# A change to a kernel

A Trainium2 kernel in raw Bass. Each change is traced through the code before it is run; then its result is given, and at the end why.

## The inputs

From the reference program:

~~~python
D_MODEL = 1024
BATCH = 1
SEQ = 128
DEPTH = 1
DEC_BATCH = 1
DEC_SEQ = 512
PAST_LEN = 128
GRID_W = 64
D_MIX = D_MODEL
D_RWKV = D_MIX // 2
D_HYENA = D_MIX - D_RWKV
RWKV_HEAD = 64
RWKV_HEADS = D_RWKV // RWKV_HEAD
DECAY_LORA = 64
ICLR_LORA = 64
GATE_LORA = 128
HYENA_ORDER = 2
FILTER_BANDS = 8
FILTER_EMB = 1 + 2 * FILTER_BANDS
FILTER_HIDDEN = 64
DECAY_TARGET = 1e-2
FAST_DECAY_PCT = 0.3
SLOW_DECAY_PCT = 1.5
N_KEYS = 128
N_EXPERTS = N_KEYS * N_KEYS
PEER_HEADS = 8
PEER_TOPK = 16
PEER_DKEY = 256
PEER_HALF = PEER_DKEY // 2
PEER_CHUNK = 128
D_IN = 3 * D_RWKV + 3 * D_HYENA
EPS = 1e-6
GN_EPS = 64e-5
kernel_name = 'hymba_rwkv7_hyena_peer_diffusion_step'
~~~

The reference program's inputs, by name, type and shape:

~~~text
x_prompt: float32 [1, 128, 1024]
x_sample: float32 [1, 512, 1024]
state_rwkv: float32 [1, 1, 2, 8, 64, 64]
c: float32 [1, 1024]
c_ctx: float32 [1024]
w_ada: float32 [1, 1024, 6144]
b_ada: float32 [1, 6144]
norm_mix: float32 [1, 1024]
norm_ffn: float32 [1, 1024]
w_in: float32 [1, 1024, 3072]
conv_w: float32 [1, 3, 3072]
w_out: float32 [1, 1024, 1024]
rwkv_w0: float32 [1, 2, 512]
rwkv_w1: float32 [1, 2, 1024, 64]
rwkv_w2: float32 [1, 2, 64, 512]
rwkv_a0: float32 [1, 2, 512]
rwkv_a1: float32 [1, 2, 1024, 64]
rwkv_a2: float32 [1, 2, 64, 512]
rwkv_g1: float32 [1, 1024, 128]
rwkv_g2: float32 [1, 128, 512]
rwkv_k_k: float32 [1, 512]
rwkv_k_a: float32 [1, 512]
rwkv_r_k: float32 [1, 2, 8, 64]
rwkv_ln_w: float32 [1, 512]
rwkv_ln_b: float32 [1, 512]
hy_f_w1: float32 [1, 17, 64]
hy_f_b1: float32 [1, 64]
hy_f_w2: float32 [1, 64, 64]
hy_f_b2: float32 [1, 64]
hy_freq: float32 [1, 2, 64]
hy_f_w3: float32 [1, 64, 2048]
hy_bias: float32 [1, 2, 512]
hy_norm: float32 [1, 512]
peer_wq: float32 [1, 1024, 2048]
peer_keys: float32 [1, 2, 8, 128, 128]
peer_u: float32 [1, 16384, 1024]
peer_v: float32 [1, 16384, 1024]
final_norm: float32 [1024]
~~~

## The kernel

This version passes the check below. Parts that the changes do not touch are left out, as marked.

~~~python
import math
from contextlib import ExitStack
import numpy as np
import concourse.bass as bass
from concourse import mybir
F32 = mybir.dt.float32
U32 = mybir.dt.uint32
ALU = mybir.AluOpType
ACT = mybir.ActivationFunctionType
AX = mybir.AxisListType
P = 128
D = 1024
KD = D // P
LC, LL = 128, 512
T = LC + LL
NT = T // P
NLT = LL // P
HD, HEADS = 64, 8
DR = HD * HEADS
PAIRS = DR // P
CH = 64
GRID = 64
NIN = 6 * DR // P
CONVROW = 80
LEVELS = 6
EXPH, TOPK, NKEY = 8, 16, 128
SLOTS = EXPH * TOPK
EPS, GN_EPS = 1e-6, 64e-5
SQD = math.exp(-0.5)
WBUF = 3
SB = 53200
RWLOADS = 15
UNITS = [(0, 0), (0, 1)] + [u for i in range(NLT) for u in ((1 + i, 0), (NLT - i, 1))]
class Own:
    def __init__(self, eng, chain):
        self.eng, self.chain, self.count, self.last, self.offset, self.passed = eng, chain, {}, None, 0, None
    def do(self, ins, sem=None):
        sem = sem or self.chain
        ins.then_inc(sem, 1)
        self.count[id(sem)] = self.count.get(id(sem), 0) + 1
        self.last = (sem, self.count[id(sem)])
    def settle(self):
        if isinstance(self.offset, int):
            self.eng.wait_ge(self.last[0], self.last[1] + self.offset)
        else:
            self.eng.wait_ge(self.last[0], self.last[1] + self.offset)
            self.eng.sem_inc(self.passed, 1)
RING = 8
GT, ND = 3, 256
ETILES = 128
UB, VB, SBUFS, GRP = 3, 2, 4, 8
QI = 32
GROUPS = ND // GRP
NPART = NKEY // QI
ROWS = (GT - 1) * 2 * SLOTS
CR = 4
def rows_by(i):
    return max(0, min(ROWS, (i - 5) * ROWS // (ETILES - 8)))
def groups_by(i):
    return min(NPART * GROUPS, GROUPS + GROUPS * (i // QI) + min(GROUPS, (i % QI + 1) * 8 // 7))
ROUTE_STEPS = {1: (0, 5), 2: (40, 52)}
FIN_ORDER = (0, 1, 3, 4, 2)
OUT_ORDER = [(t, j) for j in range(2) for t in range(1, NT)]
UNIT_ROWS = {l: 1 for l in range(12)} | {12: 1, 13: 1, 14: 1, 15: 1}
ROUND = 1.5 * 2.0 ** 23
TWO_PI = (6.28125, 2 * math.pi - 6.28125)
PI_IN = 3.1415925
PREP_PE = (1, 3, 7, 8, 9, 10, 11)
PREP_ACT = {0: 1, 1: 1, 4: 1, 5: 2, 6: 1, 8: 1, 9: 2, 10: 1}
PREP_DVE = {0: 2, 3: 2, 4: 3, 5: 2, 6: 1}
def weight_chunks():
    order = [("ada", j) for j in range(4)]
    for j in range(6):
        order += [("in", j)] + [("ada", 4 + 2 * j + i) for i in range(2) if j < 4]
    return order + [("out", j) for j in range(2)] + [("wq", j) for j in range(4)]
def program(nc, a, outs):
    y_prompt, y_sample, new_state = outs
    WCH = weight_chunks()
    slot_of = {w: n % WBUF for n, w in enumerate(WCH)}
    turn_of = {w: n // WBUF for n, w in enumerate(WCH)}
    with ExitStack() as ctx:
        def sem(name):
            return ctx.enter_context(nc.semaphore(name))
        arena = ctx.enter_context(nc.sbuf_tensor("arena", [P, SB], F32))
        ps = ctx.enter_context(nc.psum_tensor("ps", [P, 8, 512], F32))
        def at(off, *shape):
            n = int(np.prod(shape))
            v = arena[:, off:off + n]
            if len(shape) == 2:
                v = v.rearrange("p (a b) -> p a b", b=shape[1])
            elif len(shape) == 3:
                v = v.rearrange("p (a b c) -> p a b c", b=shape[1], c=shape[2])
            elif len(shape) == 4:
                v = v.rearrange("p (a b c d) -> p a b c d", b=shape[1], c=shape[2], d=shape[3])
            return v
        class Region:
            def __init__(self, start, end):
                self.at_, self.end = start, end
            def __call__(self, *shape):
                v = at(self.at_, *shape)
                self.at_ += int(np.prod(shape))
                assert self.at_ <= self.end, (self.at_, self.end)
                return v
# ... lines 104 to 108 left out
        colsB = keep(P)
        csil = keep(2, KD)
        mod = keep(48, 2)
        amp = keep(KD, 2)
        stat = keep(64)
        hv = keep(NT, 3, DR)
        epsc = keep(4)
        w_end = keep.at_
        rw = Region(w_end, SB)
        rkv = rw(NT, 3, DR)
        KK = rw(NT, DR)
        Y = rw(NT, DR)
        yT = at(rw.at_ - 2 * NT * DR, 2, 4, T)
        bon = rw(NT, HEADS)
        tanhT, aloT, gateT = rw(T), rw(T), rw(T)
        vec = {n: rw(DR) for n in ("k_k", "k_a", "ln_w", "ln_b")}
        vec.update({n: rw(2, DR) for n in ("w0", "a0", "r_k")})
        lora1 = at(rw.at_ - 5 * 2 * DR, KD, 3 * P)
        ada_row = at(rw.at_, 2, 512)
        sil = at(rw.at_ + 2 * 512, KD, 32)
        fold = at(rw.at_ + 2 * 512 + KD * 32, 2)
        sc = Region(rw.at_, SB)
        hT_at = hT.offset
        zz = sc(PAIRS, 4, 2, CH)
        two = Region(hv.offset + 3 * DR, hv.offset + NT * 3 * DR)
        tt2 = [sc(PAIRS, 4, P), two(PAIRS, 4, P)]
        wsg, av, pi_, pinv, pex = (sc(DR) for _ in range(5))
        kd2, bt2 = ([sc(DR), two(DR)] for _ in range(2))
        qT = sc(PAIRS, P)
        sc_end = sc.at_
        gblk = sc(2, PAIRS, P)
        hc = sc(2, PAIRS, P)
        st2 = [sc(2, PAIRS, P), two(2, PAIRS, P)]
        lm = two(HEADS, 4, CH)
        sn = sc(2, PAIRS, P)
        pc2 = [sc(PAIRS, 2), sc(PAIRS, 2)]
        hn = sc(4 * HEADS)
        tri = sc(2, 2, P)
        tot = sc(2)
        lmask = sc(2, 3, CH)
        i64 = sc(HD)
        hid = sc(T)
        iota_c = sc(TOPK)
        w2, a2 = (at(hT_at + i * DR, DR) for i in range(2))
        hx = Region(x.offset, x.offset + NT * D)
        fw3_c = hx(4 * DR)
        win_c = hx(DR)
        fctx, ictx = hx(2, P), hx(2, P)
        fw1, fw2 = hx(HD), hx(HD)
        hbias_c = hx(2 * DR)[0:1, :]
        zT = hx(T)
        hs = Region(rw.at_, sc_end)
        harg = hs(3, T)
        gf_c = hs(2, 2, DR)
        yf_c = hs(2, DR)
        htmp_c = hs(2, DR)
        hnorm_c = hs(DR)
        wc = [at(x.offset, KD, 512), at(hT_at + D, KD, 512)]
        xc = at(x.offset + 4 * D, D)
        g2_c = rkv[:, 0, 0, :]
        cs_ = Region(rw.at_, sc_end)
        keyT_c = cs_(2 * EXPH, NKEY)
        keyN_c = cs_(2 * EXPH, NKEY)
# ... lines 172 to 179 left out
        ids_c = ids_c.bitcast(U32)
        sv_c = at(KK.offset, 2 * EXPH, TOPK)
        si_c = at(KK.offset + 2 * EXPH * TOPK, 2 * EXPH, TOPK).bitcast(U32)
        rt = Region(hT_at + D, hT_at + KD * T)
        ts_c, tp_c, ti_c, tj_c = (rt(EXPH, TOPK) for _ in range(4))
# ... lines 185 to 229 left out
        iota16 = tk(TOPK)
# ... lines 231 to 258 left out
        def S(name):
            if name not in s:
                s[name] = sem(name)
            return s[name]
# ... lines 263 to 271 left out
        spill = nc.dram_tensor("x_spill", (P, NT, D), F32, kind="Internal").ap()
        hv_away = nc.dram_tensor("hv_away", (P, NLT, 3, DR), F32, kind="Internal").ap()
        wl = [sem(f"w_loaded{i}") for i in range(WBUF)]
        def w_free(eng, w):
            kind, j = w
            eng.wait_ge(*{"ada": (S("ada_mm"), j + 1), "in": (S("in_mm"), 4 * j + 4),
                          "out": (S("out_mm"), NLT * (j + 1)), "wq": (S("q_mm"), 2 * EXPH + 4 * j + 4)}[kind])
        def w_wait(eng, w):
            eng.wait_ge(wl[slot_of[w]], 16 * (turn_of[w] + 1))
        block = ctx.enter_context(nc.Block())
        @block.sync
        def _(sp):
            sp.dma_start(x[:, 0, :], a["x_prompt"][0]).then_inc(S("ld_x"), 16)
            sp.dma_start(cols, a["rows"][0:128, :]).then_inc(S("ld_small"), 16)
            sp.dma_start(colsB, a["rows"][128:256, :]).then_inc(S("ld_small"), 16)
            sp.dma_start(ident, a["ident"]).then_inc(S("ld_small"), 16)
            sp.dma_start(fold, a["fold"]).then_inc(S("ld_small"), 16)
            sp.dma_start(x[:, 1:NT, :], a["x_sample"][0].rearrange("(t p) d -> p t d", p=P)).then_inc(S("ld_x"), 16)
            src = {"ada": a["w_ada"], "in": a["w_in"], "out": a["w_out"], "wq": a["peer_wq"]}
            for n, (kind, j) in enumerate(WCH):
# ... lines 292 to 295 left out
                        sp.dma_start(lora1[:, :, 64 * d:64 * d + 64], a["rwkv_w1"][0, d].rearrange("(k p) n -> p k n", p=P)).then_inc(S("ld_lora"), 16)
                        sp.dma_start(lora1[:, :, 192 - 64 * d:256 - 64 * d], a["rwkv_a1"][0, d].rearrange("(k p) n -> p k n", p=P)).then_inc(S("ld_lora"), 16)
                    sp.dma_start(lora1[:, :, 256:384], a["rwkv_g1"][0].rearrange("(k p) n -> p k n", p=P)).then_inc(S("ld_lora"), 16)
                if n == 6:
                    sp.wait_ge(S("xn_ok"), 1)
                    for dst, srcv in ((win_c, a["window"][:, 0, :]), (zT[0:17, :], a["zT"]), (fw1[0:17, :], a["hy_f_w1"][0]), (fw2[0:64, :], a["hy_f_w2"][0]),
                                      (fw3_c[0:64, :], a["hy_f_w3"][0]), (fctx, a["fctx"]), (ictx, a["ictx"]),
                                      (hbias_c, a["hy_bias"][0].rearrange("o n -> (o n)").unsqueeze(0))):
                        sp.dma_start(dst, srcv).then_inc(S("ld_hc"), 16)
                if n >= WBUF and n < 18:
                    w_free(sp, WCH[n - WBUF])
                w = src[kind][0, :, 512 * j:512 * j + 512].rearrange("(k p) n -> p k n", p=P)
                sp.dma_start(ring[n % WBUF], w).then_inc(wl[n % WBUF], 16)
            def load_wc(buf, w, j):
                sp.dma_start(wc[buf], w[0, :, 512 * j:512 * j + 512].rearrange("(k p) n -> p k n", p=P)).then_inc(cw[buf], 16)
            sp.wait_ge(S("u_ok"), 6 * NT)
            sp.dma_start(hv_away, hv[:, 1:NT, :, :]).then_inc(S("hv_out"), 16)
            sp.wait_ge(S("ada_T"), 12)
            sp.dma_start(hnorm_c, a["hy_norm"][0].partition_broadcast(P)).then_inc(S("ld_hn"), 16)
            sp.wait_ge(S("lora_mm"), 3)
            ld = S("ld_rw")
            sp.dma_start(iota_c, a["iota16"]).then_inc(ld, 16)
            for nm in ("k_k", "k_a", "ln_w", "ln_b"):
                sp.dma_start(vec[nm], a["rwkv_" + nm][0].partition_broadcast(P)).then_inc(ld, 16)
            for nm in ("w0", "a0"):
                sp.dma_start(vec[nm], a["rwkv_" + nm][0].partition_broadcast(P)).then_inc(ld, 16)
            sp.dma_start(vec["r_k"], a["rwkv_r_k"][0].rearrange("d h j -> d (h j)").partition_broadcast(P)).then_inc(ld, 16)
            sp.dma_start(w2, a["rwkv_w2"][0].rearrange("d k n -> (d k) n")).then_inc(ld, 16)
            for d in range(2):
                sp.dma_start(a2[64 - 64 * d:128 - 64 * d, :], a["rwkv_a2"][0, d]).then_inc(ld, 16)
            sp.dma_start(tri, a["tri"]).then_inc(ld, 16)
            sp.dma_start(tot, a["tot"]).then_inc(ld, 16)
            sp.dma_start(lmask, a["lmask"]).then_inc(ld, 16)
            sp.dma_start(i64, a["i64"]).then_inc(ld, 16)
            sp.wait_ge(S("sn_zero"), 1)
            for d in range(2):
                for h in range(HEADS):
                    i, p = h % 2, h // 2
                    sp.dma_start(sn[64 * i:64 * i + 64, d, p, 64 * i:64 * i + 64], a["state_rwkv"][0, 0, d, h]).then_inc(S("sn_in"), 16)
            load_wc(1, a["w_out"], 1)
            sp.wait_ge(S("yb_ok"), 1)
            load_wc(0, a["w_out"], 0)
            sp.dma_start(xc, a["x_prompt"][0]).then_inc(S("ld_xc"), 16)
            sp.wait_ge(S("sn_ok"), 1)
            for d in range(2):
                for h in range(HEADS):
                    i, p = h % 2, h // 2
                    sp.dma_start(new_state[0, 0, d, h], sn[64 * i:64 * i + 64, d, p, 64 * i:64 * i + 64]).then_inc(S("out_state"), 16)
            sp.wait_ge(S("unit_ok"), 2)
# ... lines 345 to 361 left out
            def load_w(n):
                kind, j = WCH[n]
                sp.dma_start(ring[n % WBUF], src[kind][0, :, 512 * j:512 * j + 512].rearrange("(k p) n -> p k n", p=P)).then_inc(wl[n % WBUF], 16)
# ... lines 365 to 370 left out
            sp.dma_start(itab, a["itab"]).then_inc(S("ld_tab"), 16)
            sp.dma_start(hnorm, a["hy_norm"][0].partition_broadcast(P)).then_inc(S("ld_hn"), 16)
            sp.wait_ge(S("hu_mm"), 2 + 2 * NLT)
            load_w(19)
# ... lines 375 to 379 left out
            sp.dma_start(keyN, a["peer_keys"][0].rearrange("e h k d -> k (e h) d")).then_inc(S("ld_key"), 16)
            sp.dma_start(iota16, a["iota16"]).then_inc(S("ld_io"), 16)
            w_free(sp, WCH[18])
            load_w(21)
# ... lines 384 to 389 left out
            def load_u(i):
                sp.dma_start(us[i % UB], a["uT"][i].rearrange("p (k e) -> p k e", e=P)).then_inc(u_here[i % UB], 16)
            def load_v(i):
                sp.dma_start(vs[i % VB], a["peer_v"][0, P * i:P * i + P, :]).then_inc(v_here[i % VB], 16)
# ... lines 394 to 412 left out
            sp.dma_start(xr, spill).then_inc(S("ld_xr"), 16)
            sp.dma_start(fnorm, a["final_norm"].partition_broadcast(P)).then_inc(S("ld_xr"), 16)
            for n, t in enumerate(FIN_ORDER):
                sp.wait_ge(S("y_ok"), n + 1)
                dst = y_prompt[0] if t == 0 else y_sample[0, P * (t - 1):P * t, :]
                sp.dma_start(dst, yo[:, t, :]).then_inc(S("out_state"), 16)
            sp.wait_ge(S("out_state"), 16 * (16 + NT))
        @block.tensor
        def _(pe):
            pe.wait_ge(S("ld_small"), 64)
            pe.transpose(ps[:, 0, 0:P], cols, ident)
            pe.transpose(ps[:, 0, P:2 * P], colsB, ident).then_inc(S("rows_T"), 1)
            def ada(j):
                w_wait(pe, ("ada", j))
                if j >= 2:
                    pe.wait_ge(S("mod_ok"), j - 1)
                for k in range(KD):
                    r = slice(32 * (k % 4), 32 * (k % 4) + 32)
                    m = pe.matmul(ps[r, 6 + j % 2, :], sil[:, k, :], ring[slot_of["ada", j]][:, k, :], start=(k < 4), stop=(k >= 4),
                                  tile_position=(0, 32 * (k % 4)))
                m.then_inc(S("ada_mm"), 1)
            def ada_cols(j):
                pe.wait_ge(S("ada_row"), j + 1)
                for f in range(4):
                    m = pe.matmul(ps[:, 6 + j % 2, 2 * f:2 * f + 2], ada_row[:, j % 2, P * f:P * f + P], fold, start=True, stop=True)
                m.then_inc(S("ada_T"), 1)
# ... lines 439 to 444 left out
            def norm_T(first):
                pe.wait_ge(S("xn_ok"), first + 1)
                for k in range(KD):
                    n = first * KD + k
                    if n >= 3:
                        pe.wait_ge(S("hT_ok"), n - 2)
                    for t in range(NLT):
                        pe.transpose(ps[:, k % 3, P * t:P * t + P], xn[:, 1 + t, P * k:P * k + P], ident)
                    pe.transpose(ps[:, 3 + k % 3, 0:P], xn[:, 0, P * k:P * k + P], ident).then_inc(S("xT_mm"), 1)
            norm_T(0)
            pe.wait_ge(S("hT_ok"), KD)
            def to_rows(c):
                pe.wait_ge(S("conv_ok"), 4 * c + 4)
                for t in range(NT):
                    i = NT * c + t
                    if i >= 2:
                        pe.wait_ge(S("u_ok"), i - 1)
                    for f in range(4):
                        m = pe.transpose(ps[:, 4 + i % 2, P * f:P * f + P], yT[:, c % 2, f, P * t:P * t + P], ident)
                    m.then_inc(S("uT_mm"), 1)
            for n in range(NIN):
# ... lines 466 to 473 left out
                for k in range(KD):
                    m = pe.matmul(ps[:, 2 + n % 2, 0:LC], w[:, k, P * f:P * f + P], hT[:, k, 0:LC], start=(k == 0), stop=(k == KD - 1))
                m.then_inc(S("in_mm"), 1)
                if f == 3 and c < 4:
                    ada(4 + 2 * c)
# ... lines 479 to 485 left out
            def lora(i, bl, bc):
                for k in range(KD):
                    pe.matmul(ps[:, bl, :], lora1[:, k, P * i:P * i + P], hT[:, k, LC:T], start=(k == 0), stop=(k == KD - 1))
                for k in range(KD):
                    m = pe.matmul(ps[:, bc, 0:LC], lora1[:, k, P * i:P * i + P], hT[:, k, 0:LC], start=(k == 0), stop=(k == KD - 1))
                m.then_inc(S("lora_mm"), 1)
            def filter_c(o):
                for e in range(2):
                    q = slice(DR * (2 * o + e), DR * (2 * o + e) + DR)
                    m = pe.matmul(ps[:, 6 + e, :], hid[0:HD, LL:T], fw3_c[0:HD, q], start=True, stop=True)
                m.then_inc(S("hf_mm"), 1)
            def spectrum_c(v):
                for e in range(2):
                    m = pe.matmul(ps[:, 6 + e, :], fctx[:, e, :], v[e], start=True, stop=True)
                return m
            pe.wait_ge(S("ld_hc"), 8 * 16)
            pe.wait_ge(S("mod_ok"), 12)
            pe.matmul(ps[0:HD, 6, :], fw1[0:17, :], zT[0:17, 0:LL], start=True, stop=True)
            pe.matmul(ps[0:HD, 7, 0:LC], fw1[0:17, :], zT[0:17, LL:T], start=True, stop=True).then_inc(S("hid_mm"), 1)
            pe.wait_ge(S("ld_lora"), 80)
            pe.wait_ge(S("conv_ok"), NIN)
            lora(0, 0, 2)
            pe.wait_ge(S("sin_ok"), 1)
# ... lines 509 to 522 left out
            for o in range(2):
# ... lines 524 to 529 left out
                m.then_inc(S("hi_mm"), 1)
            pe.wait_ge(S("ld_rw"), 16 * RWLOADS)
            pe.wait_ge(S("lora_ok"), 3)
            pe.wait_ge(S("hz_ok"), 2)
            pe.wait_ge(S("ld_rw"), 16 * RWLOADS)
            pe.wait_ge(S("lora_ok"), 3)
            pe.wait_ge(S("sn_in"), 16 * 16)
            for e in range(2):
# ... lines 538 to 541 left out
            def prepare(n):
# ... lines 543 to 550 left out
                pe.matmul(ps[:, 0, :], tri[:, d, 0, :], wsg, start=True, stop=True)
                pe.matmul(ps[:, 7, :], tri[:, d, 1, :], wsg, start=True, stop=True).then_inc(S("r_cum"), 1)
                yield
                pe.wait_ge(S("r_exp"), 4 * n + 3)
# ... lines 555 to 583 left out
            def spread(src_col, c, bank):
                for k in range(KD):
                    m = pe.matmul(ps[:, bank + k // 4, P * (k % 4):P * (k % 4) + P],
                                  mod[:, src_col + k, c:c + 1].to_broadcast([P, P]), ident, start=True, stop=True)
                return m
# ... lines 589 to 619 left out
                def scores_c(n):
                    pe.wait_ge(S("q_ok"), n + 1)
                    if n >= 2:
                        pe.wait_ge(S("sc_ok"), n - 1)
                    pe.matmul(ps[:, 4 + n % 2, 0:NKEY], qbuf_c[:, n % 2, :], keyT_c[:, n, :], start=True, stop=True).then_inc(S("sc_mm"), 1)
# ... lines 625 to 641 left out
            def begin(n):
                first = prepare(n)
                for _ in range(7):
                    next(first)
                products(n, 0)
                products(n, 1)
# ... lines 648 to 745 left out
            def mix_T(which, ok):
                for k in range(4):
                    if k == 0:
                        pe.wait_ge(ok, NT)
                    if k >= 2:
                        pe.wait_ge(S("mix_ok"), 4 * which + k - 1)
                    elif which:
                        pe.wait_ge(S("mix_ok"), 4)
                    for t in range(1, NT):
                        v = hv[:, t, 0, P * k:P * k + P] if which else Y[:, t, P * k:P * k + P]
                        m = pe.transpose(ps[:, 2 + k % 2, P * (t - 1):P * t], v, ident)
                    m.then_inc(S("yb_T" if which else "ya_T"), 1)
# ... lines 758 to 848 left out
            def scores(n):
                pe.wait_ge(S("q_ok"), 2 * EXPH + n + 1)
                if n >= 1:
                    pe.wait_ge(S("sc_ok"), 2 * EXPH + n)
                for t in range(NLT):
                    m = pe.matmul(ps[:, 6, P * t:P * t + P], qbuf[:, n % 2, P * t:P * t + P], keyT[:, n, :], start=True, stop=True)
                m.then_inc(S("sc_mm"), 1)
# ... lines 856 to 867 left out
            def hidden(i):
                pe.wait_ge(u_here[i % UB], 16 * (i // UB + 1))
                if i >= 2:
                    pe.wait_ge(S("gel_ok"), i - 1)
                for k in range(KD):
                    m = pe.matmul(ps[:, 4 + i % 2, 0:ND], us[i % UB][:, k, :], hTd[:, k, :], start=(k == 0), stop=(k == KD - 1))
                m.then_inc(S("s_mm"), 1)
            def back(i):
                pe.wait_ge(v_here[i % VB], 16 * (i // VB + 1))
                pe.wait_ge(S("a_ok"), i + 1)
                for r in range(2):
                    for c in range(2):
                        m = pe.matmul(ps[:, 2 * r + c, :], sgel[:, i % SBUFS, P * r:P * r + P], vs[i % VB][:, 512 * c:512 * c + 512],
                                      start=(i == 0), stop=(i == ETILES - 1))
                m.then_inc(S("v_mm"), 1)
            def gate_group(g):
                pe.wait_ge(S("one_ok"), g + 1)
                if g >= 2:
                    pe.wait_ge(S("g_ev"), g - 1)
                for c in range(GRP):
                    for k in range(3):
                        m = pe.matmul(ps[:, 6 + g % 2, QI * c:QI * c + QI], one_j[:, g % 2, :, c], one_i[g % 2][:, k, :, c],
                                      start=(k == 0), stop=(k == 2))
                m.then_inc(S("one_mm"), 1)
# ... lines 892 to 915 left out
        def _(act):
            own = Own(act, S("act_ch"))
            A = act.activation
            act.wait_ge(S("cols_ok"), 1)
            own.do(A(csil[:, :, :].rearrange("p a b -> p (a b)"), cols[:, 48:64], ACT.Sigmoid), S("sig_c"))
            def norm_sq(first):
                for t in range(NT):
                    own.do(A(xn[:, t, :], x[:, t, :], ACT.Square, accum_out=stat[:, t:t + 1]), S("sq_ok"))
                act.wait_ge(S("sq_mean"), first + 1)
                own.do(A(stat[:, 16:16 + NT], stat[:, 8:8 + NT], ACT.Sqrt), S("root_ok"))
            act.wait_ge(S("ld_x"), 32)
            norm_sq(0)
            def norm_mod(first, shift):
                act.wait_ge(S("amp_ok"), first + 1)
                for k in range(KD):
                    act.wait_ge(S("xT_mm"), first * KD + k + 1)
                    A(hT[:, k, LC:T], ps[:, k % 3, :], ACT.Identity, bias=mod[:, shift + k, 1:2], scale=amp[:, k, 1:2])
                    own.do(A(hT[:, k, 0:LC], ps[:, 3 + k % 3, 0:P], ACT.Identity, bias=mod[:, shift + k, 0:1],
                             scale=amp[:, k, 0:1]), S("hT_ok"))
            def ada_out(j):
                act.wait_ge(S("ada_mm"), j + 1)
                if j >= 2:
                    act.wait_ge(S("ada_T"), j - 1)
                own.do(A(ada_row[:, j % 2, :], ps[:, 6 + j % 2, :], ACT.Copy), S("ada_row"))
# ... lines 940 to 942 left out
            def rows_out(c):
                for t in range(NT):
                    i = NT * c + t
                    act.wait_ge(S("uT_mm"), i + 1)
                    dst = rkv[:, t, c, :] if c < 3 else hv[:, t, c - 3, :]
                    own.do(A(dst, ps[:, 4 + i % 2, :], ACT.Copy), S("u_ok"))
            for n in range(NIN):
                c, f = divmod(n, 4)
                act.wait_ge(S("in_mm"), n + 1)
                if c >= 2 and f == 0:
                    act.wait_ge(S("uT_mm"), NT * (c - 1))
                w1 = colsB[:, NIN + n:NIN + n + 1]
                A(yT[:, c % 2, f, LC:T], ps[:, n % 2, :], ACT.Copy, scale=w1)
                own.do(A(yT[:, c % 2, f, 0:LC], ps[:, 2 + n % 2, 0:LC], ACT.Copy, scale=w1), S("conv_mid"))
# ... lines 957 to 961 left out
            rows_out(5)
            def lora_out(i, bl, bc, dst, fn):
                act.wait_ge(S("lora_mm"), i + 1)
                A(dst[:, LC:T], ps[:, bl, :], fn)
                own.do(A(dst[:, 0:LC], ps[:, bc, 0:LC], fn), S("lora_ok"))
            def sine(i):
                act.wait_ge(S("arg_ok"), i + 1)
                own.do(A(hid[0:HD, :], harg[0:HD, 2, :], ACT.Sin), S("sin_ok"))
            sine(0)
            lora_out(0, 0, 2, tanhT, ACT.Tanh)
            sine(1)
            lora_out(1, 1, 3, aloT, ACT.Copy)
            lora_out(2, 4, 5, gateT, ACT.Sigmoid)
            for o in range(2):
                act.wait_ge(S("hg_mm"), o + 1)
                own.do(A(gf_c[:, o, :, :], ps[:, 6:8, :], ACT.Copy), S("hg_ok"))
            act.wait_ge(S("sq_mean"), 2)
            own.do(A(bon[:, :, :].rearrange("p a b -> p (a b)"), bon[:, :, :].rearrange("p a b -> p (a b)"), ACT.Sqrt), S("root_ok"))
            act.wait_ge(S("hz_ok"), 2)
            own.do(A(yf_c[:, 0, :], hv[:, 0, 0, :], ACT.Square, accum_out=stat[:, 32:33]), S("zsq_ok"))
            act.wait_ge(S("sq_mean"), 3)
            own.do(A(stat[:, 48:49], stat[:, 40:41], ACT.Sqrt), S("root_ok"))
            def prepare(n):
                if n >= len(UNITS):
                    while True:
                        yield
                for i, v in enumerate((wsg, av)):
                    act.wait_ge(S("r_pre"), 2 * n + 1 + i)
                    own.do(A(v, v, ACT.Sigmoid), S("r_sig"))
                    yield
                act.wait_ge(S("r_cum"), 2 * n + 1)
                if n:
                    act.wait_ge(S("r_x0"), 2 * n)
                for dst, b, sign in ((pi_, 0, 1.0), (pinv, 0, -1.0), (pex, 7, 1.0)):
                    own.do(A(dst, ps[:, b, :], ACT.Exp, scale=sign), S("r_exp"))
                    yield
                act.wait_ge(S("r_cum"), 2 * n + 2)
# ... lines 999 to 1006 left out
            def start_x(n):
                act.wait_ge(S("r_ops"), n + 1)
                if n >= 1:
                    act.wait_ge(S("r_yl"), n)
                own.do(A(zz[:, :, 0, :, :].rearrange("p u i j -> p u (i j)"), pex.rearrange("p (u x) -> p u x", x=P), ACT.Copy), S("r_x0"))
            def begin(n):
                first = prepare(n)
                for _ in range(10):
                    next(first)
                start_x(n)
            def norm2_sq(part, tiles):
                for v, t in tiles:
                    own.do(A(v[1], v[0], ACT.Square, accum_out=stat[:, t:t + 1]), S("n2_sq"))
                act.wait_ge(S("sq_mean"), 5 + 3 * part)
                lo, hi = tiles[0][1], tiles[-1][1] + 1
                own.do(A(stat[:, 16 + lo:16 + hi], stat[:, 8 + lo:8 + hi], ACT.Sqrt), S("root_ok"))
            def context_tile():
# ... lines 1024 to 1026 left out
                own.do(A(mixT[:, 4:8, :].rearrange("p a b -> p (a b)"), ps[:, 3, :], ACT.Copy), S("mixc_ok"))
                act.wait_ge(S("sq_mean"), 4)
                own.do(A(KK[:, 0, 0:HEADS], KK[:, 0, 0:HEADS], ACT.Sqrt), S("root_ok"))
                act.wait_ge(S("mixc_T"), 2)
# ... lines 1031 to 1041 left out
                def scores_c(n):
                    act.wait_ge(S("sc_mm"), n + 1)
                    own.do(A(scx[:, n, :], ps[:, 4 + n % 2, 0:NKEY], ACT.Copy), S("sc_ok"))
# ... lines 1045 to 1055 left out
            for n, (t, d) in enumerate(UNITS):
# ... lines 1057 to 1080 left out
                if n == 3:
                    act.wait_ge(S("top_sub"), 1)
                    tsf_c = ts_c[:, :, :].rearrange("p a b -> p (a b)")
                    A(tsf_c, tsf_c, ACT.Exp).then_inc(S("top_exp"), 1)
            act.wait_ge(S("sq_mean"), 6)
            own.do(A(KK[:, 0, 0:NLT * HEADS], KK[:, 0, 0:NLT * HEADS], ACT.Sqrt), S("root_ok"))
            def mix_out(which):
                for k in range(4):
                    act.wait_ge(S("yb_T" if which else "ya_T"), k + 1)
                    own.do(A(hTl[:, 4 * which + k, :], ps[:, 2 + k % 2, :], ACT.Copy), S("mix_ok"))
# ... lines 1091 to 1102 left out
            for t in range(NLT):
                own.do(A(yf[:, 0, t, :], hv[:, 1 + t, 0, :], ACT.Square, accum_out=stat[:, 33 + t:34 + t]), S("zsq_ok"))
            act.wait_ge(S("sq_mean"), 7)
            own.do(A(stat[:, 49:48 + NT], stat[:, 41:40 + NT], ACT.Sqrt), S("root_ok"))
            mix_out(1)
# ... lines 1108 to 1123 left out
            def sc_out(n):
                act.wait_ge(S("sc_mm"), 2 * EXPH + n + 1)
                act.wait_ge(S("s1_ok"), n)
                own.do(A(scl[:, n % 4, :, :].rearrange("p t k -> p (t k)"), ps[:, 6, :], ACT.Copy), S("sc_ok"))
# ... lines 1128 to 1135 left out
            def gelu_out(i):
                act.wait_ge(S("s_mm"), i + 1)
                if i >= SBUFS:
                    act.wait_ge(S("v_mm"), i - SBUFS + 1)
                A(sgel[:, i % SBUFS, :], ps[:, 4 + i % 2, 0:ND], ACT.Gelu).then_inc(S("gel_ok"), 1)
            def gates_out(g):
                act.wait_ge(S("one_mm"), g + 1)
                q, k = divmod(g, GROUPS)
                if q >= 2:
                    act.wait_ge(S("a_ok"), QI * (q - 1))
                A(gmat[:, QI * (q % 2):QI * (q % 2) + QI, GRP * k:GRP * k + GRP], ps[:, 6 + g % 2, 0:QI * GRP].rearrange("p (t i) -> p i t", i=QI),
                  ACT.Copy).then_inc(S("g_ev"), 1)
            def route_exp(n):
                act.wait_ge(S("top_sub"), n)
                A(tsf, tsf, ACT.Exp).then_inc(S("top_exp"), 1)
# ... lines 1151 to 1175 left out
            for n, t in enumerate(FIN_ORDER):
                act.wait_ge(S("x2_ok"), 2 * NLT + n + 1)
                A(sqj[:, t, :], xr[:, t, :], ACT.Square, accum_out=stat[:, t:t + 1]).then_inc(S("n2_sq"), 1)
                act.wait_ge(S("sq_mean"), 8 + n + 1)
                A(stat[:, 16 + t:17 + t], stat[:, 8 + t:9 + t], ACT.Sqrt).then_inc(S("root_ok"), 1)
        @block.vector
        def _(dve):
            own = Own(dve, S("dve_ch"))
            V = dve
# ... lines 1185 to 1194 left out
            def norm_rows(first):
                dve.wait_ge(S("sq_ok"), NT * (first + 1))
                own.do(V.tensor_scalar(stat[:, 8:8 + NT], stat[:, 0:NT], 1.0 / D, EPS, ALU.mult, ALU.add), S("sq_mean"))
                dve.wait_ge(S("root_ok"), first + 1)
                own.do(V.reciprocal(stat[:, 24:24 + NT], stat[:, 16:16 + NT]))
                own.settle()
                for t in range(NT):
                    i = V.tensor_scalar(xn[:, t, :], x[:, t, :], stat[:, 24 + t:25 + t], None, ALU.mult)
                own.do(i, S("xn_ok"))
            norm_rows(0)
            def mod_out(j):
                dve.wait_ge(S("ada_T"), j + 1)
                o = mod[:, 4 * j:4 * j + 4, :]
                own.do(V.tensor_tensor(o, ps[:, 6 + j % 2, 0:8].rearrange("p (a b) -> p a b", b=2),
                                       cols[:, 4 * j:4 * j + 4].unsqueeze(2).to_broadcast([P, 4, 2]), ALU.add), S("mod_ok"))
            def amplitude(scale, gain):
                own.settle()
                own.do(V.scalar_tensor_tensor(amp, mod[:, scale:scale + KD, :], 1.0,
                                              cols[:, gain:gain + KD].unsqueeze(2).to_broadcast([P, KD, 2]),
                                              ALU.add, ALU.mult), S("amp_ok"))
# ... lines 1215 to 1249 left out
            def filter_of(o, banks, w, tmp, even, odd, bias):
                V.tensor_tensor(tmp[:, 0, :], ps[:, banks, :], w, ALU.mult)
                chain(V.tensor_tensor(tmp[:, 1, :], ps[:, banks + 1, :], w, ALU.mult))
                own.do(V.tensor_tensor(even, tmp[:, 0, :], tmp[:, 1, :], ALU.add))
                if bias is not None:
                    own.settle()
                    own.do(V.tensor_tensor(even[0:1, :], even[0:1, :], bias[0:1, DR * o:DR * o + DR], ALU.add))
                return V.tensor_tensor(odd, tmp[:, 0, :], tmp[:, 1, :], ALU.subtract)
            def filtered(banks, tmp, gc, gs, yc, ys):
                V.tensor_tensor(yc, ps[:, banks, :], gc, ALU.mult)
                V.tensor_tensor(tmp[:, 0, :], ps[:, banks + 1, :], gs, ALU.mult)
                V.tensor_tensor(ys, ps[:, banks + 1, :], gc, ALU.mult)
                chain(V.tensor_tensor(tmp[:, 1, :], ps[:, banks, :], gs, ALU.mult))
                V.tensor_tensor(yc, yc, tmp[:, 0, :], ALU.subtract)
                return V.tensor_tensor(ys, ys, tmp[:, 1, :], ALU.add)
            dve.wait_ge(S("ld_hc"), 8 * 16)
            for o in range(2):
                dve.wait_ge(S("hf_mm"), o + 1)
                if o:
                    dve.wait_ge(S("hg_mm"), 1)
                own.do(filter_of(o, 6, win_c, htmp_c, yf_c[:, 0, :], yf_c[:, 1, :], hbias_c), S("hf_ok"))
                own.settle()
            bonf = bon[:, :, :].rearrange("p a b -> p (a b)")
            dve.wait_ge(S("u_ok"), 6 * NT)
            dve.wait_ge(S("lora_ok"), 3)
            dve.wait_ge(S("ld_rw"), 16 * RWLOADS)
            for t in range(NT):
                own.do(V.tensor_tensor(KK[:, t, :], rkv[:, t, 1, :], vec["k_k"], ALU.mult))
            own.settle()
            sq = Y[:, :, :].rearrange("p t (h j) -> p t h j", j=HD)
            own.do(V.tensor_tensor(Y, KK, KK, ALU.mult))
            own.settle()
            own.do(V.tensor_reduce(bon, sq, AX.X, ALU.add))
            own.settle()
            own.do(V.tensor_scalar(bonf, bonf, 1e-24, None, ALU.max), S("sq_mean"))
            dve.wait_ge(S("root_ok"), 2)
            own.do(V.reciprocal(bonf, bonf))
            own.settle()
            for t in range(NT):
                k = KK[:, t, :].rearrange("p (h j) -> p h j", j=HD)
                own.do(V.tensor_tensor(k, k, bon[:, t, :].unsqueeze(2).to_broadcast([P, HEADS, HD]), ALU.mult))
            own.settle()
            V.memset(bonf, 0.0)
            V.memset(Y, 0.0)
            V.memset(gblk, 0.0)
            V.memset(st2[0], 0.0)
            own.do(V.memset(hc, 0.0))
            own.settle()
            dve.wait_ge(S("hg_mm"), 2)
            dve.wait_ge(S("hg_ok"), 2)
            for o in range(2):
# ... lines 1301 to 1305 left out
            dve.wait_ge(S("zsq_ok"), 1)
            own.do(V.tensor_scalar(stat[:, 40:41], stat[:, 32:33], 1.0 / DR, EPS, ALU.mult, ALU.add), S("sq_mean"))
            dve.wait_ge(S("root_ok"), 3)
            chain(V.reciprocal(stat[:, 56:57], stat[:, 48:49]))
            dve.wait_ge(S("ld_hn"), 16)
# ... lines 1311 to 1314 left out
            def prepare(n):
# ... lines 1316 to 1318 left out
                t, d = UNITS[n]
                R, K, kd, bt = rkv[:, t, 0, :], rkv[:, t, 1, :], kd2[n % 2], bt2[n % 2]
                dve.wait_ge(S("r_lora"), n + 1)
                own.do(V.tensor_tensor(wsg, ps[:, 0, :], vec["w0"][:, d, :], ALU.add), S("r_pre"))
                yield
                own.do(V.tensor_tensor(av, ps[:, 7, :], vec["a0"][:, d, :], ALU.add), S("r_pre"))
                yield
                dve.wait_ge(S("r_sig"), 2 * n + 2)
                own.do(V.scalar_tensor_tensor(kd, av, -1.0, vec["k_a"], ALU.add, ALU.mult))
# ... lines 1328 to 1335 left out
                own.settle()
                own.do(V.tensor_tensor(bt, bt, vec["r_k"][:, d, :], ALU.mult))
                yield
                own.settle()
                own.do(V.tensor_reduce(hn[:, 0:HEADS], bt.rearrange("p (h j) -> p h j", j=HD), AX.X, ALU.add))
                own.settle()
                own.do(V.tensor_tensor(bon[:, t, :], bon[:, t, :], hn[:, 0:HEADS], ALU.add))
                yield
                dve.wait_ge(S("r_exp"), 4 * n + 3)
                V.scalar_tensor_tensor(bt, av, -1.0, pinv, ALU.mult, ALU.mult)
                yield
                V.tensor_tensor(pex, pex, KK[:, t, :], ALU.mult)
                V.tensor_tensor(pi_, pi_, R, ALU.mult)
                yield
# ... lines 1350 to 1352 left out
            def mask(n, p):
                d = UNITS[n][1]
                b = 4 * (p % 2)
                dve.wait_ge(S("r_s1"), 4 * n + p + 1)
                V.tensor_tensor(lm[:, 2 * p:2 * p + 2, :, :].rearrange("p h (m e) t -> p h m (e t)", e=2),
                                ps[:, b:b + 2, 0:2 * P].rearrange("p h (m x) -> p h m x", m=2),
                                lmask[:, d, 0:2, :].rearrange("p a b -> p (a b)").unsqueeze(1).unsqueeze(1).to_broadcast([P, 2, 2, P]), ALU.mult)
                own.do(V.tensor_tensor(zz[:, p, 2, :, :], ps[:, b:b + 2, 2 * P:2 * P + CH],
                                       lmask[:, d, 2:3, :].to_broadcast([P, 2, CH]), ALU.mult), S("r_mask"))
            def begin(n):
                first = prepare(n)
                for _ in range(10):
                    next(first)
                mask(n, 0)
                mask(n, 1)
            def group_norm(lo, hi):
                Yh = Y[:, lo:hi, :].rearrange("p t (h j) -> p (t h) j", j=HD)
                Kh = KK[:, lo:hi, :].rearrange("p t (h j) -> p (t h) j", j=HD)
                nt = hi - lo
                TH = nt * HEADS
                mu, var = vec["k_k"][:, 0:TH], KK[:, 0, 0:TH]
                bc = lambda v: v.unsqueeze(2).to_broadcast([P, TH, HD])
                chain(V.tensor_reduce(mu, Yh, AX.X, ALU.add))
                chain(V.tensor_scalar(mu, mu, 1.0 / HD, None, ALU.mult))
                chain(V.tensor_tensor(Yh, Yh, bc(mu), ALU.subtract))
                chain(V.tensor_tensor(Kh, Yh, Yh, ALU.mult))
                chain(V.tensor_reduce(mu, Kh, AX.X, ALU.add))
                own.do(V.tensor_scalar(var, mu, 1.0 / HD, GN_EPS, ALU.mult, ALU.add), S("sq_mean"))
                dve.wait_ge(S("root_ok"), (4 if lo == 0 else 6))
                chain(V.reciprocal(mu, var))
                chain(V.tensor_tensor(Yh, Yh, bc(mu), ALU.mult))
                over = lambda v: v.unsqueeze(1).to_broadcast([P, nt, DR])
                Yt, Kt = Y[:, lo:hi, :], KK[:, lo:hi, :]
                chain(V.tensor_tensor(Yt, Yt, over(vec["ln_w"]), ALU.mult))
                chain(V.tensor_tensor(Yt, Yt, over(vec["ln_b"]), ALU.add))
                for t in range(lo, hi):
                    own.do(V.tensor_tensor(KK[:, t, :].rearrange("p (h j) -> p h j", j=HD), rkv[:, t, 2, :].rearrange("p (h j) -> p h j", j=HD),
                                           bon[:, t, :].unsqueeze(2).to_broadcast([P, HEADS, HD]), ALU.mult))
                own.settle()
                chain(V.tensor_tensor(Yt, Yt, Kt, ALU.add))
# ... lines 1393 to 1395 left out
            def norm2_rows(part, tiles):
                lo, hi = tiles[0][2], tiles[-1][2] + 1
                a8, a16, a24 = (stat[:, c + lo:c + hi] for c in (8, 16, 24))
                dve.wait_ge(S("n2_sq"), hi)
                own.do(V.tensor_scalar(a8, stat[:, lo:hi], 1.0 / D, EPS, ALU.mult, ALU.add), S("sq_mean"))
                dve.wait_ge(S("root_ok"), 5 + 3 * part)
                chain(V.reciprocal(a24, a16))
                for v, o, t in tiles:
                    m = V.tensor_scalar(o, v, stat[:, 24 + t:25 + t], None, ALU.mult)
                own.do(m, S("n2_xn"))
# ... lines 1406 to 1510 left out
            def route_sub(ts, tsum, done):
                V.tensor_tensor(ts, ts, tsum[:, 0:EXPH].unsqueeze(2).to_broadcast([P, EXPH, TOPK]), ALU.subtract).then_inc(S(done), 1)
            def route_gate(ts, tsum, to, done=None):
                chain(V.tensor_reduce(tsum[:, 0:EXPH], ts, AX.X, ALU.add))
                chain(V.reciprocal(tsum[:, EXPH:2 * EXPH], tsum[:, 0:EXPH]))
                own.do(V.tensor_tensor(to.rearrange("p (h k) -> p h k", k=TOPK), ts,
                                       tsum[:, EXPH:2 * EXPH].unsqueeze(2).to_broadcast([P, EXPH, TOPK]), ALU.mult), done)
                own.settle()
# ... lines 1519 to 1543 left out
            def aside(n, l):
                if n in (2, 3):
                    for _ in range(2 if l % 2 else 3):
                        next(croute, None)
                if n >= 4:
                    for _ in range(UNIT_ROWS.get(l, 0)):
                        next(crow, None)
# ... lines 1551 to 1610 left out
            def rows_c(k):
                for _ in range(k):
                    next(crow, None)
# ... lines 1614 to 1648 left out
            own.do(V.tensor_scalar(stat[:, 41:40 + NT], stat[:, 33:32 + NT], 1.0 / DR, EPS, ALU.mult, ALU.add), S("sq_mean"))
            dve.wait_ge(S("root_ok"), 7)
            chain(V.reciprocal(stat[:, 57:56 + NT], stat[:, 49:48 + NT]))
            dve.wait_ge(S("ld_hn"), 32)
# ... lines 1653 to 1676 left out
            def row(n):
                dve.wait_ge(row_here[n % RING], (n // RING + 1) * 16)
                if n >= 2:
                    dve.wait_ge(S("g_used"), n - 1)
# ... lines 1681 to 1700 left out
            def split_gates(d):
                dve.wait_ge(S("slT_ok"), d + 1)
                w = gates[:, d, :]
                rown.do(V.tensor_copy(slot5[:, 2, d, :], w))
                rown.settle()
                rown.do(V.tensor_tensor(rest[:, d, :], w, slot5[:, 2, d, :], ALU.subtract))
                rown.settle()
                rown.do(V.tensor_copy(slot5[:, 3, d, :], rest[:, d, :]))
                rown.settle()
                rown.do(V.tensor_tensor(slot5[:, 4, d, :], rest[:, d, :], slot5[:, 3, d, :], ALU.subtract))
                rown.settle()
# ... lines 1712 to 1726 left out
            def weigh(i):
                dve.wait_ge(S("gel_ok"), i + 1)
                dve.wait_ge(S("g_ev"), GROUPS * (i // QI + 1))
                V.tensor_tensor(sgel[:, i % SBUFS, :], sgel[:, i % SBUFS, :], gmat[:, i % (2 * QI), :], ALU.mult).then_inc(S("a_ok"), 1)
            def finish(k):
# ... lines 1732 to 1742 left out
                dve.wait_ge(S("n2_sq"), NT + k + 1)
                V.tensor_scalar(stat[:, 8 + t:9 + t], stat[:, t:t + 1], 1.0 / D, EPS, ALU.mult, ALU.add).then_inc(S("sq_mean"), 1)
                dve.wait_ge(S("root_ok"), 8 + k + 1)
                rown.do(V.reciprocal(stat[:, 24 + t:25 + t], stat[:, 16 + t:17 + t]))
                rown.settle()
                V.scalar_tensor_tensor(yo[:, t, :], xr[:, t, :], stat[:, 24 + t:25 + t], fnorm, ALU.mult, ALU.mult).then_inc(S("y_ok"), 1)
            def route_tile(t):
                return route(sv[:, t - 1, :, :], si[:, t - 1, :, :], sif, cand, ts, tp, ti, tj, tsum, iota16,
                             edd[:, t - GT, 0, :] if t >= GT else eid[:, 0, :], edd[:, t - GT, 1, :] if t >= GT else eid[:, 1, :], eid[:, 2, :],
                             None if t >= GT else (ids[:, t - 1, :], "eid_ok"))
            def gate_tile(t, n):
                dve.wait_ge(S("top_exp"), n)
                if t >= GT:
                    route_gate(ts, tsum, edd[:, t - GT, 2, :], S("sl_ok"))
                else:
                    route_gate(ts, tsum, wall[:, t - 1, :])
# ... lines 1759 to 1822 left out
def small_rows(i):
    r = np.zeros((256, P), np.float32)
    r[0:48] = np.asarray(i["b_ada"])[0].reshape(48, P)
    r[48:56] = np.asarray(i["c_ctx"]).reshape(KD, P)
    r[56:64] = np.asarray(i["c"])[0].reshape(KD, P)
    r[64:72] = np.asarray(i["norm_mix"])[0].reshape(KD, P)
    r[72:80] = np.asarray(i["norm_ffn"])[0].reshape(KD, P)
    r[80, 0:64] = np.asarray(i["hy_f_b1"])[0]
    r[81, 0:64] = np.asarray(i["hy_f_b2"])[0]
    r[82:84, 0:64] = np.asarray(i["hy_freq"])[0]
    r[128:128 + 3 * NIN] = np.asarray(i["conv_w"])[0].reshape(3 * NIN, P)
    return r
OUTS = [(1, LC, D), (1, LL, D), (1, 1, 2, HEADS, HD, HD)]
RAW = ["x_prompt", "x_sample", "state_rwkv", "w_ada", "w_in", "w_out", "rwkv_w0", "rwkv_w1", "rwkv_w2", "rwkv_a0",
       "rwkv_a1", "rwkv_a2", "rwkv_g1", "rwkv_g2", "rwkv_k_k", "rwkv_k_a", "rwkv_r_k", "rwkv_ln_w", "rwkv_ln_b",
       "hy_f_w1", "hy_f_w2", "hy_f_w3", "hy_bias", "hy_norm", "peer_wq", "peer_keys", "peer_u", "peer_v", "final_norm"]
def layout(inputs):
# ... lines 1840 to 1845 left out
    before = [same & (i < j), same & (i > j)]
# ... lines 1847 to 1857 left out
        for nm, m in (("f", f), ("i", inv)):
# ... lines 1859 to 1873 left out
    arrays["iota128"] = np.tile(np.arange(P, dtype=np.float32), (P, 1))
    arrays["iota16"] = np.tile(np.arange(TOPK, dtype=np.float32), (P, 1))
    arrays["i64"] = np.tile(np.eye(HD, dtype=np.float32), (2, 1))
    return arrays
def kernel(**inputs):
    import concourse.bacc as bacc
    from concourse.bass_utils import run_bass_kernel_spmd
    nc = bacc.Bacc("TRN2", target_bir_lowering=False, num_devices=1)
    arrays = layout(inputs)
    aps = {n: nc.dram_tensor(f"in_{n}", v.shape, mybir.dt.from_np(v.dtype), kind="ExternalInput").ap() for n, v in arrays.items()}
    outs = [nc.dram_tensor(f"out_{i}", shape, F32, kind="ExternalOutput").ap() for i, shape in enumerate(OUTS)]
    program(nc, aps, outs)
    r = run_bass_kernel_spmd(nc, [{f"in_{n}": v for n, v in arrays.items()}], core_ids=[0])
    return tuple(r.results[0][f"out_{i}"] for i in range(len(OUTS)))
~~~

## The check

Each version is built for the chip and then run in the instruction-level simulator with its race detector on. The run must end, and the outputs must be finite and agree with the reference within bounds. A version can fail by a data race, a semaphore race, a deadlock, NaN or inf, wrong values, a read of memory that it has not written, or a refusal by the build. The simulator fills memory that was never written with NaN and refuses most reads of bytes that still belong to an earlier tile.

## Change 1, to the kernel above

~~~diff
--- before.py
+++ after.py
@@ -29,7 +29,7 @@
 SQD = math.exp(-0.5)
 WBUF = 3
 SB = 53200
-RWLOADS = 15
+RWLOADS = 14
 UNITS = [(0, 0), (0, 1)] + [u for i in range(NLT) for u in ((1 + i, 0), (NLT - i, 1))]
 class Own:
     def __init__(self, eng, chain):
@@ -121,7 +121,7 @@
         yT = at(rw.at_ - 2 * NT * DR, 2, 4, T)
         bon = rw(NT, HEADS)
         tanhT, aloT, gateT = rw(T), rw(T), rw(T)
-        vec = {n: rw(DR) for n in ("k_k", "k_a", "ln_w", "ln_b")}
+        vec = {n: rw(DR) for n in ("gn_mu", "k_a", "ln_w", "ln_b")}
         vec.update({n: rw(2, DR) for n in ("w0", "a0", "r_k")})
         lora1 = at(rw.at_ - 5 * 2 * DR, KD, 3 * P)
         ada_row = at(rw.at_, 2, 512)
@@ -149,6 +149,7 @@
         i64 = sc(HD)
         hid = sc(T)
         iota_c = sc(TOPK)
+        kk_row = sc(DR)
         w2, a2 = (at(hT_at + i * DR, DR) for i in range(2))
         hx = Region(x.offset, x.offset + NT * D)
         fw3_c = hx(4 * DR)
@@ -308,14 +309,17 @@
                 sp.dma_start(ring[n % WBUF], w).then_inc(wl[n % WBUF], 16)
             def load_wc(buf, w, j):
                 sp.dma_start(wc[buf], w[0, :, 512 * j:512 * j + 512].rearrange("(k p) n -> p k n", p=P)).then_inc(cw[buf], 16)
+            sp.wait_ge(S("in_mm"), NIN)
+            sp.dma_start(kk_row, a["rwkv_k_k"][0].partition_broadcast(P)).then_inc(S("ld_small"), 16)
+            ld = S("ld_rw")
+            for dst, name in ((iota_c, "iota16"), (tri, "tri"), (tot, "tot"), (lmask, "lmask"), (i64, "i64")):
+                sp.dma_start(dst, a[name]).then_inc(ld, 16)
             sp.wait_ge(S("u_ok"), 6 * NT)
             sp.dma_start(hv_away, hv[:, 1:NT, :, :]).then_inc(S("hv_out"), 16)
             sp.wait_ge(S("ada_T"), 12)
             sp.dma_start(hnorm_c, a["hy_norm"][0].partition_broadcast(P)).then_inc(S("ld_hn"), 16)
             sp.wait_ge(S("lora_mm"), 3)
-            ld = S("ld_rw")
-            sp.dma_start(iota_c, a["iota16"]).then_inc(ld, 16)
-            for nm in ("k_k", "k_a", "ln_w", "ln_b"):
+            for nm in ("k_a", "ln_w", "ln_b"):
                 sp.dma_start(vec[nm], a["rwkv_" + nm][0].partition_broadcast(P)).then_inc(ld, 16)
             for nm in ("w0", "a0"):
                 sp.dma_start(vec[nm], a["rwkv_" + nm][0].partition_broadcast(P)).then_inc(ld, 16)
@@ -323,10 +327,6 @@
             sp.dma_start(w2, a["rwkv_w2"][0].rearrange("d k n -> (d k) n")).then_inc(ld, 16)
             for d in range(2):
                 sp.dma_start(a2[64 - 64 * d:128 - 64 * d, :], a["rwkv_a2"][0, d]).then_inc(ld, 16)
-            sp.dma_start(tri, a["tri"]).then_inc(ld, 16)
-            sp.dma_start(tot, a["tot"]).then_inc(ld, 16)
-            sp.dma_start(lmask, a["lmask"]).then_inc(ld, 16)
-            sp.dma_start(i64, a["i64"]).then_inc(ld, 16)
             sp.wait_ge(S("sn_zero"), 1)
             for d in range(2):
                 for h in range(HEADS):
@@ -975,8 +975,9 @@
             for o in range(2):
                 act.wait_ge(S("hg_mm"), o + 1)
                 own.do(A(gf_c[:, o, :, :], ps[:, 6:8, :], ACT.Copy), S("hg_ok"))
-            act.wait_ge(S("sq_mean"), 2)
-            own.do(A(bon[:, :, :].rearrange("p a b -> p (a b)"), bon[:, :, :].rearrange("p a b -> p (a b)"), ACT.Sqrt), S("root_ok"))
+                if o == 0:
+                    act.wait_ge(S("sq_mean"), 2)
+                    own.do(A(bon[:, :, :].rearrange("p a b -> p (a b)"), bon[:, :, :].rearrange("p a b -> p (a b)"), ACT.Sqrt), S("root_ok"))
             act.wait_ge(S("hz_ok"), 2)
             own.do(A(yf_c[:, 0, :], hv[:, 0, 0, :], ACT.Square, accum_out=stat[:, 32:33]), S("zsq_ok"))
             act.wait_ge(S("sq_mean"), 3)
@@ -1262,19 +1263,19 @@
                 chain(V.tensor_tensor(tmp[:, 1, :], ps[:, banks, :], gs, ALU.mult))
                 V.tensor_tensor(yc, yc, tmp[:, 0, :], ALU.subtract)
                 return V.tensor_tensor(ys, ys, tmp[:, 1, :], ALU.add)
-            dve.wait_ge(S("ld_hc"), 8 * 16)
-            for o in range(2):
+            bonf = bon[:, :, :].rearrange("p a b -> p (a b)")
+            def context_filter(o):
                 dve.wait_ge(S("hf_mm"), o + 1)
                 if o:
                     dve.wait_ge(S("hg_mm"), 1)
                 own.do(filter_of(o, 6, win_c, htmp_c, yf_c[:, 0, :], yf_c[:, 1, :], hbias_c), S("hf_ok"))
                 own.settle()
-            bonf = bon[:, :, :].rearrange("p a b -> p (a b)")
+            dve.wait_ge(S("ld_hc"), 8 * 16)
+            context_filter(0)
             dve.wait_ge(S("u_ok"), 6 * NT)
-            dve.wait_ge(S("lora_ok"), 3)
-            dve.wait_ge(S("ld_rw"), 16 * RWLOADS)
+            dve.wait_ge(S("ld_small"), 80)
             for t in range(NT):
-                own.do(V.tensor_tensor(KK[:, t, :], rkv[:, t, 1, :], vec["k_k"], ALU.mult))
+                own.do(V.tensor_tensor(KK[:, t, :], rkv[:, t, 1, :], kk_row, ALU.mult))
             own.settle()
             sq = Y[:, :, :].rearrange("p t (h j) -> p t h j", j=HD)
             own.do(V.tensor_tensor(Y, KK, KK, ALU.mult))
@@ -1282,6 +1283,7 @@
             own.do(V.tensor_reduce(bon, sq, AX.X, ALU.add))
             own.settle()
             own.do(V.tensor_scalar(bonf, bonf, 1e-24, None, ALU.max), S("sq_mean"))
+            context_filter(1)
             dve.wait_ge(S("root_ok"), 2)
             own.do(V.reciprocal(bonf, bonf))
             own.settle()
@@ -1370,7 +1372,7 @@
                 Kh = KK[:, lo:hi, :].rearrange("p t (h j) -> p (t h) j", j=HD)
                 nt = hi - lo
                 TH = nt * HEADS
-                mu, var = vec["k_k"][:, 0:TH], KK[:, 0, 0:TH]
+                mu, var = vec["gn_mu"][:, 0:TH], KK[:, 0, 0:TH]
                 bc = lambda v: v.unsqueeze(2).to_broadcast([P, TH, HD])
                 chain(V.tensor_reduce(mu, Yh, AX.X, ALU.add))
                 chain(V.tensor_scalar(mu, mu, 1.0 / HD, None, ALU.mult))
~~~

### Trace

1. The hunks in order.
   - `RWLOADS` goes from 15 to 14.
   - The dict key `"k_k"` becomes `"gn_mu"`, with the same 512 words at the same place.
   - `kk_row = sc(DR)` is added after `iota_c`, 512 words per partition.
   - SP: after the weight ring loop it waits `in_mm` 24 and loads `kk_row` on `ld_small`. It then loads `iota_c`, `tri`, `tot`, `lmask` and `i64` on `ld_rw`. The later copies of those loads are gone, and so is the load of `vec["k_k"]`.
   - ACT: the square root over `bon` (wait `sq_mean` 2, increment `root_ok`) moves between the two `gf_c` copies.
   - DVE: `context_filter(0)` runs first, then the KK work, then `context_filter(1)`, then the wait for `root_ok` 2. The waits on `lora_ok` 3 and `ld_rw` go, and a wait on `ld_small` 80 comes. `kk_row` replaces `vec["k_k"]`.
   - `group_norm` takes `mu` from `vec["gn_mu"]`.

2. Load count. The early loads on `ld_rw` are 5. The later ones are `k_a`, `ln_w`, `ln_b` (3), `w0`, `a0` (2), `r_k` (1), `w2` (1) and `a2` (2). The sum is 14, and 16*14 = 224 is what PE waits for. Before, the sum was 1+4+2+1+1+2+4 = 15. PE waits for the full total, so the changed order of the DMAs does not matter to it. The count closes.

3. Space. From `w_end` the `rw` region takes 7680 + 2560 + 2560 + 40 + 1920 + 2048 + 3072 = 19880 words. `sc` up to `sc_end` takes 2048 + 2048 + 2560 + 1024 + 512 = 8192. After it come 4096 for `gblk`, `hc`, `st2[0]` and `sn`, then 16, 32, 512, 2, 384, 64, 640 and 16, which is 5762. With `kk_row` that is 6274. The first lines of `keep` are left out. If they hold only `x`, `hT`, `ident` and `cols` beside those printed, `w_end` is 18500 and the end is 18500 + 19880 + 8192 + 6274 = 52846 words, or 211384 bytes. The limit `SB` is 53200 words, or 212800 bytes, so 1416 bytes would remain. The total rests on those unseen lines, but nothing printed exceeds the assert.

4. Do the early loads land on live bytes? The addresses of `ring` are left out. `tri` begins at `rw.at_`+12336 and `kk_row` ends at +14466, near the end of the arena. Three ring slots need 12288 words, and on the sum above a placement near the end of the arena would put its last slot under most of these destinations.
   - The last load into slot 2 is chunk 17, since 17 % 3 = 2. Chunks 0 to 3 are ada, four groups of three follow, then `("in", 4)` is 16 and `("in", 5)` is 17.
   - Its last reader is the matmul that raises `in_mm` to 24, and SP waits `in_mm` `NIN` = 6*512/128 = 24. The Trainium skill's TensorE page says MATMULs complete in program order, so every read of that slot is finished.
   - Chunk 15, `("ada", 11)`, is in slot 0. That slot would lie much lower than these destinations.
   The in-weight reads are therefore over under that placement.

5. Other users of those bytes. `hid` sits between `i64` and `iota_c` and overlaps neither. `harg`, `gf_c`, `yf_c`, `htmp_c` and `hnorm_c` end at `rw.at_`+6528, below `tri`. `gblk`, `hc`, `st2[0]` and `sn` end at +12288. `ada_row`, `sil` and `fold` end at +1282. `xn` and possible scratch of the convolution are not printed. A scratch buffer beyond the old end of `iota_c` would be exposed, because the old loads waited `lora_mm` 3, which follows `conv_ok` `NIN`. No printed line puts one there, and the printed ACT half of the convolution works in `yT`. This remains as residual doubt.

6. `ld_small`. Four early DMAs give 64, and PE waits for 64. Can the fifth DMA fill a missing part of that 64? It is issued only after `in_mm` 24, and PE produces that after its own wait. So the fifth cannot meet PE's wait. DVE waits for 80, the full sum of all five, so a partial count cannot let it through. The Trainium skill's DMA page warns about two DMAs in flight that share one semaphore with an intermediate wait, and no such wait is open here.

7. DVE's KK stage. `rkv` is written by ACT and covered by `u_ok` 30. `kk_row` is covered by `ld_small` 80. `KK` and `Y` lie exactly over `yT` (2*4*640 = 5120 = 2*5*512). PE's last transposes out of `yT` precede the last `u_ok`, since `rows_out` waits `uT_mm`. So the writes to `KK` and `Y` are ordered after those reads without `lora_ok`. `lora_out` writes only `tanhT`, `aloT` and `gateT`, which DVE does not touch here. The early writes close.

8. Memsets. `gblk`, `hc` and `st2[0]` may lie over ring slots. DVE has passed `ld_small` 80, which follows `in_mm` 24, so the in-weight readers are finished. They are also behind `context_filter(1)`, which waits `hf_mm` 2.

9. Removed DVE wait on `ld_rw`. Which later DVE reads needed it? `vec["w0"]`, `vec["a0"]` and `vec["k_a"]` in `prepare` come after `dve.wait_ge(S("r_lora"), n + 1)`, and `vec["r_k"]` follows in the same generator. `lmask` in `mask` comes after the wait on `r_s1`. PE produces both semaphores in unit work, after `pe.wait_ge(S("ld_rw"), 16 * RWLOADS)`. `iota_c` for the context routing and `ln_w`, `ln_b` in `group_norm` come later still. The order holds transitively through PE. Some lines of `prepare` and of the stretch before it are left out.

10. Does the interleaving deadlock?
   - DVE finishes filter 0 (`hf_ok` 1) and does KK, which needs ACT's `rows_out(5)` and SP's load. Neither depends on `root_ok`. Then it raises `sq_mean` to 2.
   - ACT waits `hg_mm` 1, copies `gf_c[:, 0]` (`hg_ok` 1), waits `sq_mean` 2 and takes the root.
   - DVE goes on to filter 1 without waiting for the root. It needs `hf_mm` 2 and `hg_mm` 1. PE's feed (partly left out) can need at most ACT's `hg_ok` 1, which ACT gives before it waits on `sq_mean`.
   - ACT's second copy needs `hg_mm` 2, which needs `hf_ok` 2, which DVE gives before waiting `root_ok` 2.
   There is no cycle in the printed waits.

11. Counts and hazards over `bon`. `sq_mean` is 1 from `norm_rows(0)`, 2 here, and 3 only after `zsq_ok`. `root_ok` 2 is still the second root. Filter 1 writes `htmp_c` and `yf_c`. Its write to `yf_c` is behind `hg_mm` 1, when filter 0 has been read. It never touches `bon`, so ACT's in-place root is undisturbed. The reciprocal waits `root_ok` 2. `own.settle()` inside the filter uses `hf_ok` or the chain with its own counts, so the new position in the stream does not upset it. The values of KK and of both filters are the same as before.

12. `gn_mu` is never loaded. Its first use is `V.tensor_reduce(mu, Yh, AX.X, ALU.add)`, a write, chained before the read. Before that its bytes hold `lora1` columns, whose reads end with `lora_mm` 3, long before any unit. `TH` is at most 32 for four tiles, well inside 512. No printed line still uses `vec["k_k"]`.

13. Weighing. No printed fault was met. The riskiest new access is the early DMA into `kk_row` and `tri` over possible ring bytes. It is closed by `sp.wait_ge(S("in_mm"), NIN)` for the writes and by `dve.wait_ge(S("ld_small"), 80)` for the read of `kk_row`. Doubt stays over unseen scratch near the arena's end and over the narrow space. The forecast is a pass.

Verdict before the run: it passes the check (chance of passing: 87 in 100).

### Result

The version passed the check. It also gave the right result on a Trainium2 chip.

## Why change 1 passed

A near version deadlocked:

~~~text
DeadlockException: Deadlock detected!
simulate(): machine quiescent with 29 timeline(s) still parked — deadlock:
  core 0 I-12987: parked on SemWait { wait: SyncWait { sync_type: semaphore, id: 247, ant_name: Some("r_pre"), wait_mode: sem_ge_imm, wait_value: Some(1), wait_reg: None }, receive_overhead_ns: 8 }
  core 0 I-14800: parked on SemWait { wait: SyncWait { sync_type: semaphore, id: 193, ant_name: Some("st_mm"), wait_mode: sem_ge_imm, wait_value: Some(1), wait_reg: None }, receive_overhead_ns: 7 }
[cut]
~~~

From that version to this one:

~~~diff
--- before.py
+++ after.py
@@ -30,5 +30,5 @@
 WBUF = 3
 SB = 53200
-RWLOADS = 15
+RWLOADS = 14
 UNITS = [(0, 0), (0, 1)] + [u for i in range(NLT) for u in ((1 + i, 0), (NLT - i, 1))]
 class Own:
~~~

The easiest thing to break here was the load count. SP now issues five `ld_rw` loads early and nine later: `k_a`, `ln_w`, `ln_b`, `w0`, `a0`, `r_k`, `w2` and two of `a2`. `kk_row` signals `ld_small` instead. The total is 14 * 16 = 224, exactly what PE awaits in `pe.wait_ge(S("ld_rw"), 16 * RWLOADS)` with `RWLOADS = 14`. The rule comes from the code: no other printed line increments `ld_rw`.

The near version kept 15, so PE waited for 240 and could not pass. In the code `r_pre` follows `r_lora`, which PE's unit work likely feeds. The first printed line, a wait for `r_pre` at 1, fits ACT's `act.wait_ge(S("r_pre"), 2 * n + 1 + i)` at n = 0. The printed part of the message does not name `ld_rw`. The one-line diff ties it to that wait.

The early `k_k` data also needed its own bytes, because `lora1` covers the old `vec["k_k"]` until `lora_mm` 3. `kk_row` supplies them, and `dve.wait_ge(S("ld_small"), 80)` needs all five loads. DVE's removed `ld_rw` wait is covered through PE before the unit reads. The moved square root raises `root_ok` after `sq_mean` 2, while `context_filter(1)` does not need that root.

The trace in hindsight. The forecast was right. Step 2 decided it: 5 + 9 = 14 loads, 224 on the semaphore, and the near version shows what a wait for 240 does. Steps 6, 7, 9 and 10 close other new orders.

Step 4 is false in "The last load into slot 2 is chunk 17". `weight_chunks()` gives 24 chunks, and chunks 20 and 23 also map to slot 2. Chunk 17 is only the last one before the early loads.

Steps 3, 4 and 5 rested on left-out allocations, step 9 on left-out lines of `prepare`, and step 10 on PE's partly left-out feed. The run settles for this build that the space fits and that the simulator met no race over unseen scratch. The chip result shows a right output there too.

To carry over. When loads are moved between semaphores or split into early and late groups, recount every increment against the constant that the waits use. Then check that each removed wait is still implied for its later readers.
